# A change to a kernel

A Trainium2 kernel in raw Bass. Each change is traced through the code before it is run; then its result is given, and at the end why.

## The inputs

From the reference program:

~~~python
D_MODEL = 1024
BATCH = 1
SEQ = 256
DEPTH = 1
HEAD_DIM = 64
SWA_HEADS = 8
SWA_KV_HEADS = 2
SWA_WINDOW = 128
SWA_BLOCK = 128
RNN_WIDTH = D_MODEL
RNN_BLOCKS = 16
RNN_BLOCK_WIDTH = RNN_WIDTH // RNN_BLOCKS
RNN_CONV = 4
RGLRU_C = 8.0
MOBA_HEADS = 8
MOBA_BLOCK = 256
MOBA_TOPK = 3
NUM_BUCKETS = 32
MAX_DISTANCE = 2048
D_FF = 2816
FFN_CONV = 3
RMS_EPS = 1e-6
NEG_INF = -1e30
N_BRANCH = 3
SWA_Q = SWA_HEADS * HEAD_DIM
SWA_KV = SWA_KV_HEADS * HEAD_DIM
MOBA_W = MOBA_HEADS * HEAD_DIM
IN_WIDTHS = (SWA_Q, SWA_KV, SWA_KV, RNN_WIDTH, RNN_WIDTH, MOBA_W, MOBA_W, MOBA_W, N_BRANCH * D_MODEL)
IN_OFFSETS = tuple(sum(IN_WIDTHS[:i + 1]) for i in range(len(IN_WIDTHS) - 1))
D_IN = sum(IN_WIDTHS)
D_MIX = SWA_Q + RNN_WIDTH + MOBA_W
DEPTH_2 = 2
CHUNK = 64
MEM_LEN = 256
HEAD_GROUP = 64
A_WIDTH = 384
B_WIDTH = 320
C_WIDTH = 320
MIX_WIDTH = A_WIDTH + B_WIDTH + C_WIDTH
N_MIX_GROUPS = MIX_WIDTH // HEAD_GROUP
C_GROUPS = C_WIDTH // HEAD_GROUP
A_KERNEL = 31
X_HEADS = 4
def setup_inputs(seed=0):
    out = dict(first_inputs(seed))
    for name, value in second_inputs(seed + 1).items():
        if name != "x":
            out[name + "_2"] = value
    return out
def setup_inputs(seed=0):
    import zlib
    import numpy as np
    out = dict(_drawn_inputs(seed))
    spreads = {}
    factors = {'norm_mix': 2.819,
     'qnorm_a': 4.773,
     'knorm_a': 8.0,
     'sinks': 5.302,
     'rnn_conv_b': 4.051,
     'rnn_gate_a_b': 8.0,
     'rnn_gate_x_b': 8.0,
     'qnorm_c': 6.119,
     'knorm_c': 8.0,
     'ffn_conv_b': 4.348,
     'ln_a_g_2': 3.002,
     'ln_a_b_2': 3.082,
     'ln_c_g_2': 3.085,
     'ln_c_b_2': 4.079,
     'norm_x_g_2': 7.356,
     'norm_mem_g_2': 4.947,
     'norm_final_g_2': 8.449,
     'norm_ffn_g_2': 3.677}
    for name, (base, spread) in spreads.items():
        noise = np.random.default_rng([zlib.crc32(name.encode()), seed]).standard_normal(out[name].shape)
        drawn = base * np.exp(spread * noise) if base else spread * noise
        out[name] = __import__('jax').numpy.asarray(drawn.astype(out[name].dtype))
    for name, factor in factors.items():
        out[name] = (out[name] * factor).astype(out[name].dtype)
    return out
~~~

## The kernel

This version passes the check below. Parts that the changes do not touch are left out, as marked.

~~~python
from contextlib import ExitStack
import numpy as np
import concourse.bass as bass
from concourse import mybir
ALU = mybir.AluOpType
ACT = mybir.ActivationFunctionType
F32 = mybir.dt.float32
F32R = mybir.dt.float32r
U32 = mybir.dt.uint32
I32 = mybir.dt.int32
AX_X = mybir.AxisListType.X
P = 128
T = 256
TB = T // P
D = 1024
DC = D // P
HD = 64
NHEAD = 16
FF = 2816
FC = FF // P
# ... lines 21 to 28 left out
RAW = 6
RING = 4
SPLIT = 3
BAND = 384
BAND_ROWS = 32
# ... lines 34 to 39 stand in the diff
LAST_PARTS = (0, 2, 1, 3)
TOKEN_PARTS = (0, 2, 1, 3)
# ... lines 42 to 52 left out
VROW = {}
_at = 0
for _n, _r in VEC:
    VROW[_n] = _at
    _at += _r
N_VEC = _at
# ... lines 59 to 65 left out
N_VEC_DMAS = vec_dmas()
N_VEC0_DMAS = sum(VROW[name] < P for name, _ in VEC)
# ... lines 68 to 73 stand in the diff
    bucket = np.where(dist < 16, dist, np.minimum(large, 31))
    out = np.zeros((32, T), np.float32)
    out[bucket, T - 1 - dist] = 1.0
    return out
def plan(w):
    groups = []
    def rows(src, k0, n):
        return src[k0 * P:(k0 + n) * P, :]
    def dense(stage, src, cols, reader, kchunks=DC, k0=0):
# ... lines 83 to 92 left out
    mods = iter(range(24))
    def modulator(n=1):
# ... lines 95 to 104 stand in the diff
    dense("qa", w_in, [(QA + 256, 256)], "act")
    dense("ka", w_in, [(KA, 64), (KA, 64), (KA + 64, 64), (KA + 64, 64)], "act")
# ... lines 107 to 161 left out
def build_program(nc, w, onehot, out, bias_dram):
    groups = plan(w)
    first_slot, at = [], 0
# ... lines 165 to 168 left out
    stage_groups = {}
    for g, (stage, _, _) in enumerate(groups):
        stage_groups.setdefault(stage, []).append(g)
    order, pair_seq, reads_at = [], {}, {}
# ... lines 173 to 179 left out
    landed_at, total, size_of, plain_no, split_no, slot_of = {}, [0] * RAW, {}, {}, {}, []
# ... lines 181 to 203 left out
    n_split = len(split_no)
    bands = nc.dram_tensor("bias_bands", (NHEAD, BAND_ROWS, BAND), F32).ap()
# ... lines 206 to 212 stand in the diff
        return RING + k % RAW if k % RAW < RAW - RING else (ring_no + k % RAW - (RAW - RING)) % RING
    ctx = ExitStack()
    with ctx:
        def sb(name, shape, dt=F32):
            return ctx.enter_context(nc.sbuf_tensor(name, shape, dt))
        sems = {}
        def sem(name):
            if name not in sems:
                sems[name] = ctx.enter_context(nc.semaphore(name))
            return sems[name]
# ... lines 223 to 225 left out
        xT = sb("xT", [P, DC, T])
        hh = sb("hh", [P, DC, T], F32R)
        hl = sb("hl", [P, DC, T], F32R)
        with nc.sbuf_tensor("opf", [P, 2, 24 * T], F32) as opf:
            pass
        oph = sb("oph", [P, 24, T], F32R)
        opl = sb("opl", [P, 24, T], F32R)
        work = sb("work", [P, DC, T])
        arena = sb("arena", [P, 5888])
        vec = sb("vec", [P, N_VEC])
# ... lines 236 to 239 left out
        cact = sb("cact", [P, DC])
        rt = sb("rt", [P, T])
        ident = sb("ident", [P, P])
        ones = sb("ones", [P, P])
# ... lines 244 to 246 left out
        consts = sb("consts", [P, 4])
        small = sb("small", [P, 2, 8])
        pair = ctx.enter_context(nc.psum_tensor("pair", [P, PAIRS, 2, 512], F32))
        misc = ctx.enter_context(nc.psum_tensor("misc", [P, 4, 512], F32))
# ... lines 251 to 263 left out
        def aview(at, *shape):
            size = int(np.prod(shape))
            v = arena[:, at:at + size]
            if len(shape) == 1:
                return v
            names = "abc"[:len(shape)]
            return v.rearrange(f"p ({' '.join(names)}) -> p {' '.join(names)}",
                               **{k: s for k, s in zip(names, shape)})
# ... lines 272 to 300 left out
                .rearrange("p (m t) -> p m t", m=2)
        mrg = aview(0, 2, 2, T)
# ... lines 303 to 308 stand in the diff
        prod = aview(2048 + 858 + 768, 3, T + 2)
        vb = aview(2048 + 858 + 768 + 774, 3, T)
        sgm = aview(5216, 2, T)
# ... lines 312 to 316 left out
        gb = aview(5216, 3, P)
# ... lines 318 to 324 stand in the diff
        x_acc = aview(0, TB, D)
        final_gain = aview(2048, D)
        token_root, token_rs = tiny[:, 4, 0:2], tiny[:, 5, 0:2]
# ... lines 328 to 335 left out
        h_hi = [ohf[:, 2 * D + b * 512:2 * D + (b + 1) * 512] for b in range(2)]
        h_lo = [olf[:, 2 * D + b * 512:2 * D + (b + 1) * 512] for b in range(2)]
# ... lines 338 to 344 left out
        def mod_bank(a, b):
            return misc[:, 2, 384 + a:384 + b]
        def summed(i):
            return arena[:, 4096:4096 + T] if i == dve_no[21] else macc[:, i % 2]
# ... lines 349 to 357 left out
        def _(sp):
# ... lines 359 to 362 left out
            for _, slots, _ in groups:
                for parts, _ in slots:
                    if plain_no.get(n) in LATE_SPARE:
                        sp.wait_ge(sem("merged_f"), 4)
                    elif freed_by[n] is not None:
# ... lines 368 to 376 stand in the diff
                        sp.dma_start(dst[:, c0:c0 + nc_, at_:at_ + width],
                                     src.rearrange("(c p) m -> p c m", p=P)[:, :, col:col + width])\
# ... lines 379 to 381 left out
            def source(e, k):
                j, r = (0, k) if k < 4 else ((k - 4) // 6 + 1, (k - 4) % 6)
                if j < JE and r < 4:
                    src = (wg, wu)[r // 2][e, (r % 2) * 512:(r % 2 + 1) * 512, j * 512:(j + 1) * 512]
                    return src.rearrange("(c p) m -> p c m", p=P), 512
                half = r - 4 if j < JE else r
                row = (j - 1) * 512 + half * 256
                return wd[e, row:row + 256, :].rearrange("(c p) m -> p c m", p=P), D
            def load(E, e, k):
                r = moe_raw(k)
                sp.wait_ge(sem("lo_ready"), E * MOE_SLOTS + (n_split + k - RAW + 1))
                src, width = source(e, k % MOE_SLOTS)
# ... lines 394 to 422 left out
            def link(ins):
                st["chain"] += 1
                ins.then_inc(sem("pool_chain"), 1)
                pool.wait_ge(sem("pool_chain"), st["chain"])
# ... lines 427 to 482 left out
            pool.wait_ge(sem("mod_summed"), 1)
# ... lines 484 to 500 left out
                pool.wait_ge(sem("dve_read"), reads_at[stage_groups[("down", "down2")[l]][-1]])
                link(pool.memset(yap[:, :, 0:30], 0.0))
                pool.memset(prod[:, :, 0:2], 0.0).then_inc(sem("mix_padded"), 1)
                pool.wait_ge(sem("h_lo"), DC * (NORM[f"mix{l}"] + 1))
# ... lines 505 to 520 left out
            pool.wait_ge(sem("h_lo"), DC * (NORM["x1"] + 1))
# ... lines 522 to 532 left out
        def _(act):
            st = {"hi": 0}
            def ahead(i):
                while st["hi"] <= min(i, n_split - 1):
                    i_, n = st["hi"], slot_of[st["hi"]]
                    st["hi"] += 1
                    act.wait_ge(sem(f"landed{raw_of(n)}"), landed_at[n])
                    if i_ >= SPLIT:
                        act.wait_ge(sem("slot_used"), i_ - SPLIT + 1)
                    size = size_of[n]
                    act.copy(whi[:, i_ % SPLIT, 0:size], raw[:, raw_of(n), 0:size]).then_inc(sem("hi_ready"), 1)
            def ahead_of(g, n=2):
                ahead(split_no[first_slot[g]] + n)
            def group(g):
                last = first_slot[g] + len(groups[g][1]) - 1
                ahead(split_no[last] + 2)
                act.wait_ge(sem("slot_used"), split_no[last] + 1)
                return pair[:, pair_seq[g] % PAIRS, :, 0:T]
            def norm(name, src, after, shift=None):
                k = NORM[name]
                for j in range(4):
                    g = stage_groups[after][j]
                    ahead(split_no[first_slot[g]] + len(groups[g][1]) + 1)
                    act.wait_ge(sem("dve_read"), reads_at[g])
                    act.activation(work[:, 2 * j:2 * j + 2, :], src[:, 2 * j:2 * j + 2, :], ACT.Square).then_inc(sem("sq_ready"), 1)
                act.wait_ge(sem("squares_summed"), SUMS.index(name) + 1)
                act.activation(rt[:], misc[:, 0, 0:T], ACT.Sqrt, bias=consts[:, 0:1], scale=1.0 / D)\
# ... lines 560 to 569 stand in the diff
                        act.activation(hh[:, c], work[:, c], ACT.Identity, bias=mod[:, shift + c:shift + c + 1])\
                            .then_inc(sem("h_hi"), 1)
            act.wait_ge(sem("c_landed"), 16)
            act.activation(cact[:], cact[:], ACT.Silu).then_inc(sem("c_ready"), 1)
            for j in range(4):
                act.wait_ge(sem("x_turned"), j + 1)
                act.copy(xT[:, 2 * j:2 * j + 2, :], banks[:, j, :].rearrange("p (c t) -> p c t", c=2)).then_inc(sem("x_copied"), 1)
                act.wait_ge(sem("x_copied"), j + 1)
                act.activation(start_sq[:, 2 * j:2 * j + 2, :], xT[:, 2 * j:2 * j + 2, :], ACT.Square).then_inc(sem("sq_ready"), 1)
            def row_copy(i):
                act.wait_ge(sem("mod_direct"), i + 1)
                act.copy(mod_row(i)[1], mod_row(i)[0]).then_inc(sem("mod_row"), 1)
            row_copy(0)
            row_copy(1)
            act.wait_ge(sem("squares_summed"), 1)
            act.activation(rt[:], misc[:, 0, 0:T], ACT.Sqrt, bias=consts[:, 0:1], scale=1.0 / D)\
                .then_inc(sem("root_ready"), 1)
# ... lines 587 to 600 left out
            def gates(t):
                act.wait_ge(sem("rnn_gates"), t + 1)
                act.activation(xrp[:, t, 3:3 + T], misc[:, 1 + 2 * (t % 2), 0:T], ACT.Sigmoid,
                               bias=vec[:, VROW["rnn_gate_a_b"] + t:VROW["rnn_gate_a_b"] + t + 1]).then_inc(sem("rnn_r"), 1)
                act.activation(work[:, t], misc[:, 1 + 2 * (t % 2), T:2 * T], ACT.Sigmoid,
                               bias=vec[:, VROW["rnn_gate_x_b"] + t:VROW["rnn_gate_x_b"] + t + 1]).then_inc(sem("rnn_i"), 1)
# ... lines 607 to 661 left out
                .then_inc(sem("root_ready"), 1)
# ... lines 663 to 721 left out
                    act.wait_ge(sem("dve_read"), reads_at[ups[j - 1]])
# ... lines 723 to 726 left out
            for l in range(2):
# ... lines 728 to 731 left out
                        act.wait_ge(sem("dve_read"), reads_at[stage_groups[f"mixa{l}"][0]])
# ... lines 733 to 747 left out
                for c in range(DC):
                    act.wait_ge(sem("mem_turned"), 4 * l + c // 2 + 1)
                    act.activation(oph[:, c], misc[:, c // 2, (c % 2) * T:(c % 2 + 1) * T], ACT.Copy,
                                   scale=vec[:, mg + c:mg + c + 1]).then_inc(sem("mem_hi"), 1)
# ... lines 752 to 768 left out
                act.wait_ge(sem("squares_summed"), SUMS.index(f"v{l}") + 1)
                act.activation(rt[:], misc[:, 1, 0:T], ACT.Sqrt, bias=consts[:, 0:1], scale=1.0 / 320).then_inc(sem("root_ready"), 1)
# ... lines 771 to 782 left out
                act.wait_ge(sem("squares_summed"), SUMS.index(f"a{l}") + 1)
                act.activation(rt[:], misc[:, 1, 0:T], ACT.Sqrt, bias=consts[:, 0:1], scale=1.0 / 384).then_inc(sem("root_ready"), 1)
                la = VROW["ln_a_b_2"] + 3 * l
                for t in range(3):
                    act.wait_ge(sem("a_scaled"), 3 * l + t + 1)
                    act.activation(y8[:, t], y8[:, t], ACT.Silu, bias=vec[:, la + t:la + t + 1]).then_inc(sem("a_done"), 1)
                act.wait_ge(sem("a_done"), 3 * (l + 1))
                act.wait_ge(sem("bc_done"), 6 * (l + 1))
                act.activation(work[:], y8, ACT.Square).then_inc(sem("mix_sq"), 1)
                values(1)
                act.wait_ge(sem("squares_summed"), SUMS.index(f"y{l}") + 1)
                act.activation(rt[:], misc[:, 0, 0:T], ACT.Sqrt, bias=consts[:, 0:1], scale=1.0 / 64)\
                    .then_inc(sem("root_ready"), 1)
                values(2)
                for c in range(DC):
# ... lines 798 to 807 stand in the diff
                    act.wait_ge(sem("x_negmax"), 4 * l + h + 1)
                    if h >= 2:
# ... lines 810 to 816 stand in the diff
                xexp(0)
                for h in range(4):
# ... lines 819 to 822 left out
                    act.copy(queries[0][:, 2 * h:2 * h + 2, :], misc[:, 2 + h % 2, :].rearrange("p (a b) -> p a b", a=2))\
                        .then_inc(sem("x_pt_sb"), 1)
                    if h >= 1:
# ... lines 826 to 842 stand in the diff
                act.wait_ge(sem("slot_used"), E * MOE_SLOTS + (n_split + k - SPLIT + 1))
                act.copy(whi[:, q, :], raw[:, r, :]).then_inc(sem("hi_ready"), 1)
            for j, g in enumerate(stage_groups["xo1"]):
                ahead(split_no[first_slot[g]] + 2)
                act.wait_ge(sem("dve_read"), reads_at[g])
                for c in (2 * j, 2 * j + 1):
                    gain_at = VROW["norm_ffn_g_2"] + DC + c
                    act.activation(work[:, c], xT[:, c], ACT.Copy, scale=vec[:, gain_at:gain_at + 1]).then_inc(sem("h_scaled"), 1)
                act.activation(router_sq[:, 2 * j:2 * j + 2, :], xT[:, 2 * j:2 * j + 2, :], ACT.Square).then_inc(sem("sq_ready"), 1)
                if j in (1, 2):
                    moe_hi(0, j - 1)
            act.wait_ge(sem("squares_summed"), SUMS.index("ffn1") + 1)
            act.activation(token_root, misc[:, 0:2, 0], ACT.Sqrt, bias=consts[:, 0:1], scale=1.0 / D).then_inc(sem("root_ready"), 1)
# ... lines 856 to 858 left out
            for n, q in enumerate(TOKEN_PARTS):
                act.wait_ge(sem("hn_turned"), n + 1)
                act.activation(hn_hi[:, q // 2, (q % 2) * 512:(q % 2 + 1) * 512], banks[:, n, :], ACT.Copy,
                               scale=token_rs[:, q // 2:q // 2 + 1]).then_inc(sem("h_hi"), 1)
# ... lines 863 to 927 left out
            for n, q in enumerate(LAST_PARTS):
                act.wait_ge(sem("moe_added"), n + 1)
                act.activation(work[:, 2 * n:2 * n + 2, :].rearrange("p a b -> p (a b)"), x_acc[:, q // 2, (q % 2) * 512:(q % 2 + 1) * 512],
                               ACT.Square, accum_out=tiny[:, 6, n:n + 1]).then_inc(sem("fin_sq"), 1)
                if n == 1:
                    act.wait_ge(sem("fin_sq"), 2)
                    act.activation(tiny[:, 7, 0:2], tiny[:, 6, 0:2], ACT.Identity, bias=consts[:, 0:1], scale=1.0 / D)\
                        .then_inc(sem("fin_sq"), 1)
            act.wait_ge(sem("fin_sq"), 5)
            for i in range(TB):
                act.activation(token_root[:, i:i + 1], tiny[:, 6, 2 + i:3 + i], ACT.Sqrt, bias=tiny[:, 7, i:i + 1], scale=1.0 / D)\
                    .then_inc(sem("root_ready"), 1)
            act.wait_ge(sem("h_scaled"), DC * (NORM["ffn1"] + 1) + 3)
            for m in range(2):
                act.activation(x_acc[:, 0, m * 512:(m + 1) * 512], work[:, 4 * m:4 * m + 2, :].rearrange("p a b -> p (a b)"), ACT.Copy,
                               scale=token_rs[:, 0:1]).then_inc(sem("x_copied"), 1)
        @block.tensor
        def _(pe):
            def three(out_, w_hi, w_lo, x_hi, x_lo, start, stop, weights_move=False):
                for i, (a, b) in enumerate(((w_hi, x_hi), (w_hi, x_lo), (w_lo, x_hi))):
                    lhs, rhs = (b, a) if weights_move else (a, b)
                    ins = pe.matmul(out_, lhs, rhs, start=start and i == 0, stop=stop and i == 2)
                return ins
            def free_pair(g):
                q = pair_seq[g]
# ... lines 953 to 958 stand in the diff
                slots = groups[g][1]
                done = 0
                for k, (_, nch) in enumerate(slots):
                    n = first_slot[g] + k
                    i = split_no[n]
                    pe.wait_ge(sem("lo_ready"), i + 1)
                    halves = [(m, c) for m in range(2) for c in range(nch)]
                    if each_chunk is not None:
                        halves = [(m, c) for c in range(nch) for m in range(2)]
                    for m, c in halves:
                        x = chunk0 + done + c
                        if each_chunk is not None and m == 0:
                            pe.wait_ge(*each_chunk(x))
                        wh, wl = whi[:, i % SPLIT, c * 256:(c + 1) * 256], wlo[:, i % SPLIT, c * 256:(c + 1) * 256]
                        start, stop = done + c == 0, k == len(slots) - 1 and c == nch - 1
                        if weights_move:
                            tok = slice(m * P, (m + 1) * P)
                            ins = three(pair[:, q, m, 0:width], wh[:, 0:width], wl[:, 0:width], xh[:, x, tok],
# ... lines 977 to 983 stand in the diff
                pe.wait_ge(sem("mod_summed"), dve_no[j] + 1)
                for m in range(2):
                    ins = pe.matmul(mod_bank(2 * j + m, 2 * j + m + 1), summed(dve_no[j])[:, m * P:(m + 1) * P], ones[:, 0:1],
                                    start=True, stop=True)
                ins.then_inc(sem("mod_columns"), 1)
            def mod_product(j):
                n, i = mod_slots[j], pe_no[j]
# ... lines 991 to 1005 stand in the diff
                for c in (2 * j, 2 * j + 1):
                    ins = pe.matmul(misc[:, 0, 0:T], ones[:], squares[:, c], start=(c == 0), stop=(c == DC - 1))
                if j == 3:
                    ins.then_inc(sem("squares_summed"), 1)
            def into_norm(stage, name, xh, xl, **how):
                each = how.pop("each_chunk", None)
                for j, g in enumerate(stage_groups[stage]):
# ... lines 1013 to 1019 stand in the diff
            pe.wait_ge(sem("x_landed"), 16)
# ... lines 1021 to 1044 left out
            pe.wait_ge(sem("root_ready"), 1)
# ... lines 1046 to 1166 left out
            for l in range(2):
# ... lines 1168 to 1203 left out
                for g in range(5):
                    dst = misc[:, 0, g * P:(g + 1) * P] if g < 4 else misc[:, 1, 0:P]
# ... lines 1206 to 1224 left out
                ins.then_inc(sem("squares_summed"), 1)
# ... lines 1226 to 1230 left out
                ins.then_inc(sem("squares_summed"), 1)
                values(2)
                pe.wait_ge(sem("y_rs"), l + 1)
                for c in range(DC):
                    rows = slice(32 * (c // 4), 32 * (c // 4) + 32)
                    ins = pe.matmul(misc[:, c // 2, (c % 2) * T:(c % 2 + 1) * T], spread[rows, (c % 4) * P:(c % 4 + 1) * P],
                                    rt[rows, :], start=True, stop=True)
# ... lines 1238 to 1247 stand in the diff
                    for i in range(TB):
                        for c in range(2):
                            q_hi, q_lo = [q[:, 2 * h + c, i * P:(i + 1) * P] for q in queries]
# ... lines 1251 to 1253 left out
                pe.wait_ge(sem("dve_read"), reads_at[stage_groups[f"xq{l}"][-1]])
                x_scores(0)
                x_scores(1)
                for h in range(4):
# ... lines 1258 to 1271 left out
                    for dt in range(2):
                        for mc in range(2):
                            v_hi, v_lo = [v[:, mc, h * T + dt * P:h * T + (dt + 1) * P] for v in values_at]
                            p_hi, p_lo = [p[:, 2 * h + mc, :] for p in queries]
                            ins = three(x_bank(l, h)[:, dt * T:(dt + 1) * T], v_hi, v_lo, p_hi, p_lo, mc == 0, mc == 1)
                    ins.then_inc(sem("x_o"), 1)
# ... lines 1278 to 1287 stand in the diff
                                        start=(c == 0), stop=(c == DC - 1))
                if j == 3:
                    ins.then_inc(sem("logits_done"), 1)
                pe.wait_ge(sem("sq_ready"), 4 * NORM["ffn1"] + j + 1)
# ... lines 1292 to 1295 left out
                if j == 3:
                    ins.then_inc(sem("squares_summed"), 1)
# ... lines 1298 to 1329 left out
                        pe.wait_ge(sem("h_lo"), DC * NORM["ffn1"] + 2 * (b // 2) + 2)
# ... lines 1331 to 1430 left out
        def _(dve):
            st = {"lo": 0, "chain": 0}
            def link(ins):
                st["chain"] += 1
                ins.then_inc(sem("dve_chain"), 1)
                dve.wait_ge(sem("dve_chain"), st["chain"])
            def ahead(i):
                while st["lo"] <= min(i, n_split - 1):
                    i_, n = st["lo"], slot_of[st["lo"]]
                    st["lo"] += 1
                    dve.wait_ge(sem("hi_ready"), i_ + 1)
                    size = size_of[n]
                    dve.tensor_tensor(wlo[:, i_ % SPLIT, 0:size], raw[:, raw_of(n), 0:size],
                                      whi[:, i_ % SPLIT, 0:size].bitcast(F32), ALU.subtract).then_inc(sem("lo_ready"), 1)
            def ahead_of(g, n=2):
                ahead(split_no[first_slot[g]] + n)
            def group(g):
                last = first_slot[g] + len(groups[g][1]) - 1
                ahead(split_no[last] + 2)
                dve.wait_ge(sem("slot_used"), split_no[last] + 1)
                return pair[:, pair_seq[g] % PAIRS, :, 0:T]
            def col(name, i):
                return vec[:, VROW[name] + i:VROW[name] + i + 1]
            def low(dst, src, hi, name):
                dve.tensor_tensor(dst, src, hi.bitcast(F32), ALU.subtract).then_inc(sem(name), 1)
            def norm(name, src, gains, shift=None):
                k = NORM[name]
                if name != "mix":
                    dve.wait_ge(sem("root_ready"), ROOTS.index(name) + 1)
                    link(dve.reciprocal(rt[:], rt[:]))
                def scaled(c):
                    dve.scalar_tensor_tensor(work[:, c], src[:, c], gains(c), rt[:], ALU.mult, ALU.mult)\
                        .then_inc(sem("h_scaled"), 1)
                def lowered(c):
                    dve.wait_ge(sem("h_hi"), DC * k + c + 1)
                    if shift is None:
                        low(hl[:, c], work[:, c], hh[:, c], "h_lo")
                    else:
                        dve.scalar_tensor_tensor(hl[:, c], work[:, c], mod[:, shift + c:shift + c + 1],
# ... lines 1470 to 1489 stand in the diff
                        link(ins)
                    else:
                        ins.then_inc(sem("mod_summed"), 1)
            def add_modulated(g, j, gate):
# ... lines 1494 to 1497 left out
                ins.then_inc(sem("dve_read"), 1)
            dve.memset(stage_rows, 0.0).then_inc(sem("rows_cleared"), 1)
            link(dve.memset(brow, NEG))
            dve.wait_ge(sem("c_ready"), 1)
# ... lines 1502 to 1513 stand in the diff
                a, b = 2 * j0, 2 * j1
                link(dve.tensor_tensor(mod[:, a:b], vec[:, bm + a:bm + b], mod_bank(a, b), ALU.add))
# ... lines 1516 to 1605 left out
            dve.wait_ge(sem("root_ready"), ROOTS.index("qk") + 1)
# ... lines 1607 to 1645 left out
                    .then_inc(sem("dve_read"), 1)
# ... lines 1647 to 1649 left out
                dve.wait_ge(sem("dve_read"), reads_at[stage_groups["branch_a"][j]])
# ... lines 1651 to 1687 left out
                dve.wait_ge(sem("dve_read"), reads_at[g])
# ... lines 1689 to 1711 left out
                                ins.then_inc(sem("dve_read"), 1)
                            elif m == 1:
                                link(ins)
                    dve.wait_ge(sem("dve_read"), reads_at[ups[j]])
# ... lines 1716 to 1733 left out
            def add_plain(g, j):
                ps = group(g)
                dve.tensor_tensor(xT[:, 2 * j:2 * j + 2, :], ps, xT[:, 2 * j:2 * j + 2, :], ALU.add).then_inc(sem("dve_read"), 1)
            for l in range(2):
# ... lines 1738 to 1742 left out
                    dve.tensor_tensor(yap[:, t, 30:30 + T], ps[:, 0], sgm[:, t % 2], ALU.mult).then_inc(sem("dve_read"), 1)
                dve.wait_ge(sem("dve_read"), reads_at[g])
# ... lines 1745 to 1773 left out
                dve.tensor_tensor(prod[:, 0:2, 2:2 + T], ps, cg[:, 0:2, :], ALU.mult).then_inc(sem("dve_read"), 1)
# ... lines 1775 to 1778 left out
                dve.tensor_tensor(prod[0:64, 2, 2:2 + T], ps[0:64, 0], cg[0:64, 2, :], ALU.mult).then_inc(sem("dve_read"), 1)
# ... lines 1780 to 1794 left out
                dve.wait_ge(sem("root_ready"), ROOTS.index(f"v{l}") + 1)
# ... lines 1796 to 1809 left out
                dve.wait_ge(sem("dve_read"), reads_at[stage_groups[f"mix_binuv{l}"][0]])
# ... lines 1811 to 1830 left out
                dve.wait_ge(sem("root_ready"), ROOTS.index(f"a{l}") + 1)
# ... lines 1832 to 1836 left out
                dve.wait_ge(sem("root_ready"), ROOTS.index(f"y{l}") + 1)
                dve.reciprocal(rt[:], rt[:]).then_inc(sem("y_rs"), 1)
# ... lines 1839 to 1843 left out
                for c in range(DC):
                    dve.wait_ge(sem("y_hi"), DC * l + c + 1)
                    low(hl[:, c], work[:, c], hh[:, c], "y_lo")
# ... lines 1847 to 1863 stand in the diff
                        "xo_lo")
                x_max(0)
                for h in range(4):
# ... lines 1867 to 1869 left out
                    dve.wait_ge(sem("x_exp"), 2 * (4 * l + h + 1))
                    link(dve.reciprocal(small[:, b, 6:8], small[:, b, 4:6]))
                    for i in range(TB):
                        dve.tensor_scalar(xp[:, b, i], xp[:, b, i], small[:, b, 6 + i:7 + i], None, ALU.mult).then_inc(sem("x_p"), 1)
# ... lines 1874 to 1877 left out
                        x_out_low(h - 1)
# ... lines 1879 to 1901 stand in the diff
            link(dve.tensor_copy(logit[:], misc[:, 2:4, 0:NE]))
# ... lines 1903 to 1906 left out
            dve.wait_ge(sem("root_ready"), ROOTS.index("ffn1") + 1)
            link(dve.reciprocal(token_rs, token_root))
            dve.tensor_tensor(topw[:, :, 0], topw[:, :, 0], token_rs, ALU.mult).then_inc(sem("top_gap"), 1)
# ... lines 1910 to 1925 left out
                dve.wait_ge(sem("h_hi"), DC * NORM["ffn1"] + n + 1)
                dve.scalar_tensor_tensor(hn_lo[part], banks[:, n, :], token_rs[:, q // 2:q // 2 + 1], hn_hi[part].bitcast(F32),
                                         ALU.mult, ALU.subtract).then_inc(sem("h_lo"), 1)
# ... lines 1929 to 2042 left out
            for m in range(2):
                dve.wait_ge(sem("moe_added"), 2 * m + 1)
                dve.wait_ge(sem("fin_sq"), 1 + 3 * m)
                dve.tensor_tensor(work[:, 4 * m:4 * m + 2, :].rearrange("p a b -> p (a b)"), x_acc[:, 0, m * 512:(m + 1) * 512],
                                  final_gain[:, m * 512:(m + 1) * 512], ALU.mult).then_inc(sem("h_scaled"), 1)
            dve.wait_ge(sem("root_ready"), len(ROOTS) + 2)
            dve.reciprocal(token_rs, token_root).then_inc(sem("h_scaled"), 1)
            dve.wait_ge(sem("h_scaled"), DC * (NORM["ffn1"] + 1) + 3)
            for m in range(2):
                cols = slice(m * 512, (m + 1) * 512)
                dve.scalar_tensor_tensor(x_acc[:, 1, cols], x_acc[:, 1, cols], token_rs[:, 1:2], final_gain[:, cols], ALU.mult, ALU.mult)\
                    .then_inc(sem("fin_scaled"), 1)
_INS = ['x', 'c', 'w_mod', 'b_mod', 'norm_mix', 'norm_ffn', 'w_in', 'qnorm_a', 'knorm_a', 'sinks', 'rnn_conv_w',
# ... lines 2056 to 2080 left out
~~~

## The check

Each version is built for the chip and then run in the instruction-level simulator with its race detector on. The run must end, and the outputs must be finite and agree with the reference within bounds. A version can fail by a data race, a semaphore race, a deadlock, NaN or inf, wrong values, a read of memory that it has not written, or a refusal by the build. The simulator fills memory that was never written with NaN and refuses most reads of bytes that still belong to an earlier tile.

## Change 1, to the kernel above

~~~diff
--- before.py
+++ after.py
@@ -34,6 +34,8 @@
 LATE_MODS = (20, 22, 23)
 SPARE_MODS = {0: RING, 1: RING + 1, 21: RING, 22: RING + 1, 23: RING}
 LATE_SPARE = (21, 22)
+SHARED_MOD = 7
+SHARED_AT = 4
 PAIRS = 2
 MOE_SLOTS = 6 * JE
 SCATTER_AT = (1, 2, 5, 6)
@@ -68,6 +70,7 @@
 SUMS = ["mix", "ffn"] + [f"{k}{l}" for l in range(2) for k in ("mix", "v", "a", "y", "x", "ffn")]
 ROOTS = SUMS[:1] + ["qk"] + SUMS[1:]
 NORM = {"mix": 0, "ffn": 1, "mix0": 2, "x0": 3, "ffn0": 4, "mix1": 5, "x1": 6, "ffn1": 7}
+SCALED = {"mix": 0, "ffn": 1, "mix0": 2, "mix1": 3, "ffn1": 4}
 def bucket_onehot():
     dist = np.arange(T)
     large = 16 + (np.log(np.maximum(dist, 1).astype(np.float32) / 16) / np.float32(np.log(2048 / 16)) * 16).astype(np.int32)
@@ -95,10 +98,9 @@
         for _ in range(n):
             j = next(mods)
             dense("mod", w["w_mod"][0], [(j * 256, 256)], None)
-    modulator(7)
+    modulator(8)
     for j in range(4):
         dense("xr", w_in, [(XR + j * 256, 256)], "act")
-        modulator(j == 0)
     for j in range(4):
         dense("yr", w_in, [(YR + j * 256, 256)], "act")
     dense("qa", w_in, [(QA, 256)], "act")
@@ -206,7 +208,7 @@
     mod_slots = [first_slot[g] for g in stage_groups["mod"]]
     mod_on_pe = (0, 2, 5, 7, *LATE_MODS)
     pe_no = {j: i for i, j in enumerate(mod_on_pe)}
-    dve_mods = [j for j in range(24) if j not in mod_on_pe]
+    dve_mods = [j for j in range(24) if j not in mod_on_pe or j == SHARED_MOD]
     dve_no = {j: i for i, j in enumerate(dve_mods)}
     column_no = {j: i for i, j in enumerate([1, 3, 4, 0, 2, 5, 6, 7, *range(8, 24)])}
     def moe_raw(k):
@@ -303,6 +305,8 @@
         acc = aview(0, 3, 2, T)
         sg = aview(1536, 3, T)
         uf = aview(2304, 3, T)
+        gate_n = aview(0, 3, T)
+        down_n = aview(768, 2, T)
         y8 = aview(0, DC, T)
         yap = aview(2048, 3, T + 30)
         cg = aview(2048 + 858, 3, T)
@@ -318,7 +322,11 @@
         sq3 = cg
         m_tok = work[:, :, :].rearrange("p a b -> p (a b)").rearrange("p (i d) -> p i d", i=TB)
         m_sq = oph[:, 0:8, :].rearrange("p a b -> p (a b)").rearrange("p (i d) -> p i d", i=TB)
-        queries, keys_at = [b[:, 0:8, :] for b in (oph, opl)], [b[:, 8:16, :] for b in (oph, opl)]
+        xin, keys_at = [b[:, 0:8, :] for b in (oph, opl)], [b[:, 8:16, :] for b in (oph, opl)]
+        queries = [hh, hl]
+        fin = [b[:, 16:24, :] for b in (oph, opl)]
+        def up2_out(k, j):
+            return (oph, opl)[k][:, j] if j < 16 else (hh, hl)[k][:, j - 16]
         values_at = [b[:, 16:24, :].rearrange("p a b -> p (a b)").rearrange("p (i d) -> p i d", i=TB) for b in (oph, opl)]
         xp = aview(0, 2, 2, T)
         router_sq = aview(1024, DC, T)
@@ -368,9 +376,9 @@
                         j = plain_no.get(freed_by[n])
                         if j is None:
                             sp.wait_ge(sem("lo_ready"), split_no[freed_by[n]] + 1)
-                        elif j in pe_no:
+                        if j in pe_no:
                             sp.wait_ge(sem("mod_direct"), pe_no[j] + 1)
-                        else:
+                        if j in dve_no:
                             sp.wait_ge(sem("mod_summed"), dve_no[j] + 1)
                     dst = raw[:, raw_of(n), :].rearrange("p (c m) -> p c m", m=256)
                     for src, c0, nc_, col, width, at_ in parts:
@@ -560,10 +568,20 @@
                     .then_inc(sem("root_ready"), 1)
                 if name != "ffn1":
                     high(name, shift)
+            def split_high(src, after, dst, gain_at):
+                for j in range(4):
+                    g = stage_groups[after][j]
+                    ahead(split_no[first_slot[g]] + len(groups[g][1]) + 1)
+                    act.wait_ge(sem("dve_read"), reads_at[g])
+                    for c in (2 * j, 2 * j + 1):
+                        act.activation(dst[:, c], src[:, c], ACT.Copy, scale=vec[:, gain_at + c:gain_at + c + 1]).then_inc(sem("h_hi"), 1)
+                    act.activation(work[:, 2 * j:2 * j + 2, :], src[:, 2 * j:2 * j + 2, :], ACT.Square).then_inc(sem("sq_ready"), 1)
             def high(name, shift=None):
-                k = NORM[name]
+                k = SCALED[name]
                 for c in range(DC):
                     act.wait_ge(sem("h_scaled"), DC * k + c + 1)
+                    if name == "mix" and c == 1:
+                        ahead_of(stage_groups["xr"][0], 1)
                     if shift is None:
                         act.copy(hh[:, c], work[:, c]).then_inc(sem("h_hi"), 1)
                     else:
@@ -798,10 +816,14 @@
                     act.wait_ge(sem("y_scaled"), DC * l + c + 1)
                     act.copy(hh[:, c], work[:, c]).then_inc(sem("y_hi"), 1)
                 values(3)
-                norm(f"x{l}", xT, f"mixout{l}")
+                split_high(xT, f"mixout{l}", xin[0], VROW["norm_x_g_2"] + DC * l)
                 for j, g in enumerate(stage_groups[f"xq{l}"]):
                     ps = group(g)
                     act.copy(queries[0][:, 2 * j:2 * j + 2, :], ps).then_inc(sem("kvq_hi"), 1)
+                    if j == 1:
+                        act.wait_ge(sem("squares_summed"), SUMS.index(f"x{l}") + 1)
+                        act.activation(token_root, misc[:, 2:4, 0], ACT.Sqrt, bias=consts[:, 0:1], scale=1.0 / D)\
+                            .then_inc(sem("root_ready"), 1)
                 ahead_of(stage_groups[f"xo{l}"][0])
                 def xexp(h):
                     b = h % 2
@@ -810,7 +832,7 @@
                         act.wait_ge(sem("x_pt"), 4 * l + h - 1)
                     for i in range(TB):
                         act.activation(xp[:, b, i], misc[:, b, i * T:(i + 1) * T], ACT.Exp, bias=small[:, b, 2 + i:3 + i],
-                                       scale=1.0 / 16, accum_out=small[:, b, 4 + i:5 + i]).then_inc(sem("x_exp"), 1)
+                                       scale=token_rs[:, i:i + 1], accum_out=small[:, b, 4 + i:5 + i]).then_inc(sem("x_exp"), 1)
                 def x_out(h):
                     act.wait_ge(sem("x_o"), 4 * l + h + 1)
                     act.copy(hh[:, 2 * h:2 * h + 2, :], x_bank(l, h).rearrange("p (a b) -> p a b", a=2)).then_inc(sem("xo_hi"), 1)
@@ -826,17 +848,20 @@
                         x_out(h - 1)
                 x_out(3)
                 if l == 0:
-                    norm("ffn0", xT, "xo0")
+                    split_high(xT, "xo0", fin[0], VROW["norm_ffn_g_2"])
+                    act.wait_ge(sem("squares_summed"), SUMS.index("ffn0") + 1)
+                    act.activation(rt[:], misc[:, 0, 0:T], ACT.Sqrt, bias=consts[:, 0:1], scale=1.0 / D).then_inc(sem("root_ready"), 1)
                     ups2 = stage_groups["up2"]
                     for j in range(FC + 1):
                         if j < FC:
-                            ps = group(ups2[j])
+                            ahead_of(ups2[j], 2)
                             if j >= 3:
                                 act.wait_ge(sem("dve_read"), reads_at[ups2[j - 3]])
-                            act.activation(sg[:, j % 3], ps[:, 0], ACT.Silu).then_inc(sem("up2_silu"), 1)
+                            act.wait_ge(sem("up2_gate"), j + 1)
+                            act.activation(sg[:, j % 3], gate_n[:, j % 3], ACT.Silu).then_inc(sem("up2_silu"), 1)
                         if j >= 1:
                             act.wait_ge(sem("dve_read"), reads_at[ups2[j - 1]])
-                            act.copy(oph[:, j - 1], uf[:, (j - 1) % 3]).then_inc(sem("u2_hi"), 1)
+                            act.copy(up2_out(0, j - 1), uf[:, (j - 1) % 3]).then_inc(sem("u2_hi"), 1)
             def moe_hi(E, k):
                 r, q = moe_raw(k), (n_split + k) % SPLIT
                 act.wait_ge(sem(f"landed{r}"), E * (16 * JE) + (total[r] + 16 * (k // RAW + 1)))
@@ -953,6 +978,8 @@
                 if q >= PAIRS:
                     before = order[q - PAIRS]
                     pe.wait_ge(sem(f"{groups[before][2]}_read"), reads_at[before])
+            def operand(x, c):
+                return x(c) if callable(x) else x[:, c]
             def dense_group(g, xh, xl, weights_move=False, width=256, chunk0=0, each_chunk=None):
                 free_pair(g)
                 q = pair_seq[g] % PAIRS
@@ -977,7 +1004,7 @@
                                         xl[:, x, tok], start, stop, True)
                         else:
                             col = slice(m * P, (m + 1) * P)
-                            ins = three(pair[:, q, m, 0:T], wh[:, col], wl[:, col], xh[:, x], xl[:, x], start, stop)
+                            ins = three(pair[:, q, m, 0:T], wh[:, col], wl[:, col], operand(xh, x), operand(xl, x), start, stop)
                     ins.then_inc(sem("slot_used"), 1)
                     done += nch
             def mod_columns(j):
@@ -991,15 +1018,21 @@
                 if i < 4:
                     pe.wait_ge(sem("x_copied"), i + 1)
                 pe.wait_ge(sem(f"landed{raw_of(n)}"), landed_at[n])
-                for c in range(DC):
+                chunks = SHARED_AT if j == SHARED_MOD else DC
+                for c in range(chunks):
                     ins = pe.matmul(mod_row(i)[0], cact[:, c:c + 1], raw[:, raw_of(n), c * 256:(c + 1) * 256],
-                                    start=(c == 0), stop=(c == DC - 1))
+                                    start=(c == 0), stop=(c == chunks - 1))
                 ins.then_inc(sem("mod_direct"), 1)
             def mod_turned(j):
                 pe.wait_ge(sem("mod_row"), pe_no[j] + 1)
+                if j == SHARED_MOD:
+                    pe.wait_ge(sem("mod_summed"), dve_no[j] + 1)
                 for m in range(2):
+                    if j == SHARED_MOD:
+                        pe.matmul(mod_bank(2 * j + m, 2 * j + m + 1), summed(dve_no[j])[:, m * P:(m + 1) * P], ones[:, 0:1],
+                                  start=True, stop=False)
                     ins = pe.matmul(mod_bank(2 * j + m, 2 * j + m + 1), mod_row(pe_no[j])[1][:, m * P:(m + 1) * P], ones[0:1, 0:1],
-                                    start=True, stop=True)
+                                    start=j != SHARED_MOD, stop=True)
                 ins.then_inc(sem("mod_columns"), 1)
             def sums(k, j, squares=work):
                 pe.wait_ge(sem("sq_ready"), 4 * k + j + 1)
@@ -1013,7 +1046,16 @@
                     dense_group(g, xh, xl, each_chunk=each if j == 0 else None, **how)
                     if j >= 1:
                         sums(NORM[name], j - 1)
-                sums(NORM[name], 3)
+                if name != "ffn0":
+                    sums(NORM[name], 3)
+            def token_sums(k, j):
+                pe.wait_ge(sem("sq_ready"), 4 * k + j + 1)
+                for c in (2 * j, 2 * j + 1):
+                    for i in range(TB):
+                        ins = pe.matmul(misc[:, 2 + i, 0:1], work[:, c, i * P:(i + 1) * P], ones[:, 0:1],
+                                        start=(c == 0), stop=(c == DC - 1))
+                if j == 3:
+                    ins.then_inc(sem("squares_summed"), 1)
             def h_chunk(k):
                 return lambda c: (sem("h_lo"), DC * k + c + 1)
             pe.wait_ge(sem("consts_ready"), 1)
@@ -1238,10 +1280,14 @@
                     if c % 2:
                         ins.then_inc(sem("y_spread"), 1)
                 values(3)
-                into_norm(f"mixout{l}", f"x{l}", hh, hl, each_chunk=lambda c: (sem("y_lo"), DC * l + c + 1))
                 k1 = NORM[f"x{l}"]
+                for i, g in enumerate(stage_groups[f"mixout{l}"]):
+                    dense_group(g, hh, hl, each_chunk=(lambda c: (sem("y_lo"), DC * l + c + 1)) if i == 0 else None)
                 for i, g in enumerate(stage_groups[f"xq{l}"]):
-                    dense_group(g, hh, hl, each_chunk=h_chunk(k1) if i == 0 else None)
+                    dense_group(g, *xin, each_chunk=h_chunk(k1) if i == 0 else None)
+                    if i == 0:
+                        for j in range(4):
+                            token_sums(k1, j)
                 def x_scores(h):
                     if h >= 2:
                         pe.wait_ge(sem("x_exp"), 2 * (4 * l + h - 1))
@@ -1278,10 +1324,13 @@
                 if l == 0:
                     into_norm("xo0", "ffn0", hh, hl, each_chunk=lambda c: (sem("xo_lo"), c // 2 + 1))
                     for i, g in enumerate(stage_groups["up2"]):
-                        dense_group(g, hh, hl, each_chunk=h_chunk(NORM["ffn0"]) if i == 0 else None)
-                    into_norm("down2", "mix1", oph, opl, each_chunk=lambda c: (sem("u2_lo"), c + 1))
+                        dense_group(g, *fin, each_chunk=h_chunk(NORM["ffn0"]) if i == 0 else None)
+                        if i == 0:
+                            sums(NORM["ffn0"], 3)
+                    into_norm("down2", "mix1", lambda c: up2_out(0, c), lambda c: up2_out(1, c),
+                              each_chunk=lambda c: (sem("u2_lo"), c + 1))
             def routed(j):
-                pe.wait_ge(sem("h_scaled"), DC * NORM["ffn1"] + 2 * j + 2)
+                pe.wait_ge(sem("h_scaled"), DC * SCALED["ffn1"] + 2 * j + 2)
                 for c in (2 * j, 2 * j + 1):
                     for i in range(TB):
                         ins = pe.matmul(misc[:, 2 + i, 0:NE], work[:, c, i * P:(i + 1) * P], rw[:, c, :],
@@ -1470,20 +1519,28 @@
                                                  hh[:, c].bitcast(F32), ALU.add, ALU.subtract).then_inc(sem("h_lo"), 1)
                 for c in range(DC):
                     scaled(c)
+                    if name == "mix" and c == 1:
+                        ahead_of(stage_groups["xr"][0], 0)
                     if c >= 1 and name != "ffn1":
                         lowered(c - 1)
                 if name != "ffn1":
                     lowered(DC - 1)
+            def split_low(k, src, pair_no, hi, dst, gain_at):
+                for c in (2 * pair_no, 2 * pair_no + 1):
+                    dve.wait_ge(sem("h_hi"), DC * k + c + 1)
+                    dve.scalar_tensor_tensor(dst[:, c], src[:, c], vec[:, gain_at + c:gain_at + c + 1], hi[:, c].bitcast(F32),
+                                             ALU.mult, ALU.subtract).then_inc(sem("h_lo"), 1)
             def mod_slot(j):
                 n = mod_slots[j]
                 dve.wait_ge(sem(f"landed{raw_of(n)}"), landed_at[n])
                 i = dve_no[j]
                 if i >= 2:
                     dve.wait_ge(sem("mod_columns"), column_no[dve_mods[i - 2]] + 1)
-                for c in range(DC):
+                first = SHARED_AT if j == SHARED_MOD else 0
+                for c in range(first, DC):
                     row = raw[:, raw_of(n), c * 256:(c + 1) * 256]
-                    if c == 0:
-                        ins = dve.tensor_scalar(summed(i), row, cact[:, 0:1], None, ALU.mult)
+                    if c == first:
+                        ins = dve.tensor_scalar(summed(i), row, cact[:, c:c + 1], None, ALU.mult)
                     else:
                         ins = dve.scalar_tensor_tensor(summed(i), row, cact[:, c:c + 1], summed(i), ALU.mult, ALU.add)
                     if c < DC - 1:
@@ -1502,12 +1559,12 @@
             mod_slot(1)
             mod_slot(3)
             mod_slot(4)
+            mod_slot(6)
+            mod_slot(SHARED_MOD)
             dve.wait_ge(sem("pe_start"), 1)
             dve.tensor_copy(vec[:, 0:P], misc[:, 1, 0:P]).then_inc(sem("vec_ready"), 1)
             dve.wait_ge(sem("root_ready"), 1)
             link(dve.reciprocal(rt[:], rt[:]))
-            mod_slot(6)
-            ahead_of(stage_groups["xr"][0], 0)
             bm = VROW["b_mod"]
             def modulation(j0, j1):
                 dve.wait_ge(sem("mod_columns"), j1)
@@ -1847,17 +1904,21 @@
                 memory_low("xv", 3)
                 for j, g in enumerate(stage_groups[f"mixout{l}"]):
                     add_plain(g, j)
-                norm(f"x{l}", xT, lambda c: col("norm_x_g_2", DC * l + c))
+                    split_low(NORM[f"x{l}"], xT, j, xin[0], xin[1], VROW["norm_x_g_2"] + DC * l)
                 for j, g in enumerate(stage_groups[f"xq{l}"]):
                     ps = group(g)
                     dve.wait_ge(sem("kvq_hi"), 12 * l + 8 + j + 1)
                     low(queries[1][:, 2 * j:2 * j + 2, :], ps, queries[0][:, 2 * j:2 * j + 2, :], "dve_read")
+                dve.wait_ge(sem("root_ready"), ROOTS.index(f"x{l}") + 1)
+                link(dve.reciprocal(token_rs, token_root))
+                link(dve.tensor_scalar(token_rs, token_rs, 1.0 / 16, None, ALU.mult))
                 ahead_of(stage_groups[f"xo{l}"][0])
                 def x_max(h):
                     b = h % 2
                     dve.wait_ge(sem("x_scores"), 4 * l + h + 1)
                     link(dve.tensor_reduce(small[:, b, 0:2], misc[:, b, :].rearrange("p (i m) -> p i m", i=TB), AX_X, ALU.max))
-                    dve.tensor_scalar(small[:, b, 2:4], small[:, b, 0:2], -1.0 / 16, None, ALU.mult).then_inc(sem("x_negmax"), 1)
+                    dve.scalar_tensor_tensor(small[:, b, 2:4], small[:, b, 0:2], -1.0, token_rs, ALU.mult, ALU.mult)\
+                        .then_inc(sem("x_negmax"), 1)
                 def x_out_low(h):
                     dve.wait_ge(sem("xo_hi"), 4 * l + h + 1)
                     low(hl[:, 2 * h:2 * h + 2, :], x_bank(l, h).rearrange("p (a b) -> p a b", a=2), hh[:, 2 * h:2 * h + 2, :],
@@ -1879,23 +1940,33 @@
                 x_out_low(3)
                 for j, g in enumerate(stage_groups[f"xo{l}"]):
                     add_plain(g, j)
+                    if l == 0:
+                        split_low(NORM["ffn0"], xT, j, fin[0], fin[1], VROW["norm_ffn_g_2"])
                     if l == 1 and j in (1, 2):
                         moe_lo(0, j - 1)
                 if l == 0:
-                    norm("ffn0", xT, lambda c: col("norm_ffn_g_2", c))
+                    dve.wait_ge(sem("root_ready"), ROOTS.index("ffn0") + 1)
+                    link(dve.reciprocal(rt[:], rt[:]))
                     ups2 = stage_groups["up2"]
                     for j in range(FC + 1):
                         if j < FC:
                             ps = group(ups2[j])
+                            if j >= 3:
+                                dve.wait_ge(sem("up2_silu"), j - 2)
+                            dve.tensor_tensor(gate_n[:, j % 3], ps[:, 0], rt[:], ALU.mult).then_inc(sem("up2_gate"), 1)
+                        if j >= 1:
+                            dve.wait_ge(sem("u2_hi"), j)
+                            low(up2_out(1, j - 1), uf[:, (j - 1) % 3], up2_out(0, j - 1), "u2_lo")
+                        if j < FC:
                             dve.wait_ge(sem("up2_silu"), j + 1)
                             if j >= 3:
                                 dve.wait_ge(sem("u2_lo"), j - 2)
                             dve.tensor_tensor(uf[:, j % 3], ps[:, 1], sg[:, j % 3], ALU.mult).then_inc(sem("dve_read"), 1)
-                        if j >= 1:
-                            dve.wait_ge(sem("u2_hi"), j)
-                            low(opl[:, j - 1], uf[:, (j - 1) % 3], oph[:, j - 1], "u2_lo")
                     for j, g in enumerate(stage_groups["down2"]):
-                        add_plain(g, j)
+                        ps = group(g)
+                        link(dve.tensor_tensor(down_n, ps, rt[:].unsqueeze(1).to_broadcast([P, 2, T]), ALU.mult))
+                        dve.tensor_tensor(xT[:, 2 * j:2 * j + 2, :], down_n, xT[:, 2 * j:2 * j + 2, :], ALU.add)\
+                            .then_inc(sem("dve_read"), 1)
             ahead(n_split - 1)
             dve.wait_ge(sem("moe_consts"), 3)
             dve.wait_ge(sem("logits_done"), 1)
~~~

### Trace

1. The hunks in order.
 - Constants: `SHARED_MOD = 7`, `SHARED_AT = 4`, and a new table `SCALED` = mix 0, ffn 1, mix0 2, mix1 3, ffn1 4.
 - Plan: `modulator(8)` replaces seven plus one after the first `xr` group.
 - `dve_mods` gains 7, so `dve_no` shifts for later slots.
 - Views: `gate_n`, `down_n` in the arena; `xin` takes the first eight chunks of `oph`/`opl`; `queries` become `hh`/`hl`; `fin` is chunks 16 to 23; `up2_out` is new.
 - SP: two independent `if`s wait on `mod_direct` and `mod_summed`.
 - ACT: `split_high` is added; `high` counts with `SCALED`; the `x{l}` and `ffn0` norms are replaced; exp takes `scale=token_rs`; up2 reads `gate_n`.
 - PE: `operand`, split mod 7, `token_sums` into `misc` banks 2 and 3, moved last `ffn0` sums, `routed` on `SCALED`.
 - DVE: `split_low`, split mod 7, moved mod slots, replaced norms, the late normalisation in up2 and down2.

2. Mod 7. ACT, PE and DVE share the slot. PE runs chunks 0 to 3 with `stop=(c == chunks - 1)`; DVE runs `range(first, DC)` = 4 to 7, starting with `tensor_scalar` at c = 4, linking c = 4, 5, 6 and raising `mod_summed` at c = 7. `mod_turned` waits for both and adds two products in one column, `start=True, stop=False` then `start=False, stop=True`. Each PE matmul without the first flag adds where the bit is set, as the Trainium skill's PSUM page puts it, so the column holds the sum. Is the raw slot freed too early? SP now runs `if j in pe_no` and `if j in dve_no`, so for 7 it waits for both readers. For `j is None` neither test holds. That closes.

3. The moved DVE slots. `dve_mods` begins 1, 3, 4, 6, 7. `mod_slot(6)` has i = 3 and waits `mod_columns` >= `column_no[3] + 1` = 2; `mod_slot(7)` has i = 4 and waits for `column_no[4] + 1` = 3. Both now stand before `vec_ready`. Whether PE issues columns 1, 3 and 4 before waiting on something that DVE has still to give rests on lines 1021 to 1044, which are left out. This stays open.

4. The attention input. Does `xin` clash with live data? `split_high` writes `oph` 0 to 7 after `dve_read` of `mixout`; `keys_at` is 8 to 15 and `values_at` 16 to 23, so no overlap. `split_low` waits `h_hi` >= 8k + c + 1. For x0, k = 3: the first wait is 25, and mix, ffn and mix0 gave 24, so the first copy meets it. The last of x0 is 32. ffn0, k = 4, takes 33 to 40. The `h_hi` and `h_lo` totals remain eight per norm up to x1, so pool's `h_lo` wait on `NORM["x1"]` keeps its sense.

5. Queries in `hh`. ACT writes `queries[0]` after `group(g)`, whose `slot_used` wait follows the whole of `mixout` on PE, the last reader of `hh`. Later, `x_out(h)` overwrites `hh` chunks 2h and 2h+1 after `x_o` reaches 4l + h + 1; those chunks held the probabilities that this matmul read. The other heads' chunks differ. That is ordered.

6. `token_sums`. Bank 2 and bank 3 take column 0 for i = 0, 1. At j = 0 each has c = 0 with `start`; at j = 3, c = 7 has `stop`, and `squares_summed` rises once. ACT reads `misc[:, 2:4, 0]` after that wait. The next write of those banks, the turned probabilities, comes after `x_exp`, which follows `x_negmax`, which needs `token_rs`, which needs `root_ready`. The read is ordered. `token_rs` reaches exp through `x_negmax`, so its value is there and its bytes are written. The scale is a [P, 1] pointer on ACT, which the skill's ScalarE page allows.

7. up2. j = 0: DVE forms `gate_n[:, 0]`, raises `up2_gate` to 1; ACT waits for 1, raises `up2_silu` to 1; DVE waits for 1 and writes `uf`. j = 1: DVE forms the gate first, then waits `u2_hi` >= 1; ACT copies `uf` for j - 1 = 0 after its own silu of j = 1, which `up2_gate` = 2 permits. So no circle. j = 21 is the last product; at j = 22 only the low part of 21 goes to `hl[:, 5]`. Outputs 16 to 21 land in `hh` 0 to 5, whose last readers, `xo0`, ended before. `fin` at 16 to 23 is untouched by outputs 0 to 15. `down2` then multiplies by `rt`, which is right because the second factor is linear in the row scale.

8. Now the counter that lost increments. `h_scaled` rises in DVE's `scaled(c)`, once for each chunk of each `norm` call. Removed here are `norm(f"x{l}", ...)` for l = 0 and l = 1, and `norm("ffn0", ...)`: 3 × 8 = 24 increments. Do the replacements raise it? `split_high` raises `h_hi` and `sq_ready`; `split_low` raises `h_lo`. Neither raises `h_scaled`. The remaining calls are mix, ffn, mix0, mix1, 32 in all, and ACT's `xo1` loop adds 8 for ffn1: 40.

9. The changed waits agree: `routed(j)` waits 8 × 4 + 2j + 2, which is 34 at j = 0 and 40 at j = 3. `high` for mix1 waits 25 to 32. Are there others? At the end of ACT stands an untouched `act.wait_ge(sem("h_scaled"), DC * (NORM["ffn1"] + 1) + 3)`: 8 × 8 + 3 = 67. The diff does not touch it, and `NORM["ffn1"]` is still 7. The same line stands in DVE.

10. What can still arrive? DVE's last loop adds 2, m = 0 and m = 1, and `dve.reciprocal(token_rs, token_root).then_inc(sem("h_scaled"), 1)` adds 1. That makes 43. Before the change it was 64 + 2 + 1 = 67, exactly the constant, so no spare increments from unseen lines covered the gap; the diff adds none either. The wait for 67 needs 24 more than ever come.

11. ACT stops before its two `x_copied` copies, DVE before its `scalar_tensor_tensor` into `x_acc[:, 1, ...]` and its `fin_scaled` increments. Both engines sit at a wait with nothing left to issue elsewhere that raises the semaphore. The output stores that depend on them cannot complete.

12. Could something earlier fail first? Steps 4 to 7 found orders for the new accesses; step 3's open point would itself be a hang. The certain fault is the stale target of 67 on both engines, so the forecast is a run that reaches the final scaling and hangs there.

Verdict before the run: it deadlocks (chance of passing: 3 in 100).

### Result

The version deadlocked.

~~~text
DeadlockException: Deadlock detected!
simulate(): machine quiescent with 9 timeline(s) still parked — deadlock:
  The program has branches, so an instruction said to be still to come may never run.
  Core 0: DVE is stuck at I-24838 (TensorScalarPtr, kernel.py:2124): h_scaled (Sem150) is 43 and must be >= 67. Everything found on this core that adds to it has run; DVE I-24836 (Reciprocal, kernel.py:2120) is the last in program order.
  Core 0: ACT is stuck at I-5028 (Activation, kernel.py:967): h_scaled (Sem150) is 43 and must be >= 67. Everything found on this core that adds to it has run; DVE I-24836 (Reciprocal, kernel.py:2120) is the last in program order.
  Core 0: PL is stuck at I-24855 (EventSemaphore, just after kernel.py:539): barrier_Pool_Activation_PE_DVE_SP_gather (Sem96) is 1 and must be >= 4. SP I-24852 (Drain, just after kernel.py:426) would add 1, but comes 5 instructions after I-1269, where SP is stuck; 2 more instructions would add to it.
  Core 0: PE is stuck at I-24849 (EventSemaphore, just after kernel.py:1392): barrier_Pool_Activation_PE_DVE_SP_release (Sem97) is 0 and must be >= 1. PL I-24856 (EventSemaphore) would add 4, but comes 1 instruction after I-24855, where PL is stuck.
  Core 0: SP is stuck at I-1269 (DMACopy, kernel.py:426): x_copied 
~~~

## Trying a fix

Steps 8 to 10 found this fault: ACT and DVE wait for `h_scaled` >= 67 where it ends at 43, the 24 increments of three removed norms missing. A repair has to take both targets from `SCALED`, as `routed` does: 8 × 5 + 3 = 43. The message's last line is cut.

~~~diff
--- before.py
+++ after.py
@@ -963,5 +963,5 @@
                 act.activation(token_root[:, i:i + 1], tiny[:, 6, 2 + i:3 + i], ACT.Sqrt, bias=tiny[:, 7, i:i + 1], scale=1.0 / D)\
                     .then_inc(sem("root_ready"), 1)
-            act.wait_ge(sem("h_scaled"), DC * (NORM["ffn1"] + 1) + 3)
+            act.wait_ge(sem("h_scaled"), DC * (SCALED["ffn1"] + 1) + 3)
             for m in range(2):
                 act.activation(x_acc[:, 0, m * 512:(m + 1) * 512], work[:, 4 * m:4 * m + 2, :].rearrange("p a b -> p (a b)"), ACT.Copy,
@@ -2119,5 +2119,5 @@
             dve.wait_ge(sem("root_ready"), len(ROOTS) + 2)
             dve.reciprocal(token_rs, token_root).then_inc(sem("h_scaled"), 1)
-            dve.wait_ge(sem("h_scaled"), DC * (NORM["ffn1"] + 1) + 3)
+            dve.wait_ge(sem("h_scaled"), DC * (SCALED["ffn1"] + 1) + 3)
             for m in range(2):
                 cols = slice(m * 512, (m + 1) * 512)
~~~

Both targets become 43, which the count reaches only when the two gain products and the reciprocal of `token_root` have finished, so each wait still covers all its producers. No increment moves. The run already passed every earlier wait, which leaves the last scaling, the stores and the comparison with the reference. A value error in the late normalisation that the hang hid is the remaining risk, and it looks small. Chance of passing: 90 in 100.

The patched version passed the check.

The run confirms that a target of 43 lets both engines finish and that the outputs agree with the reference; it was not run on a chip. The patch cures the fault: the target is the full count, so ACT and DVE still wait for both gain products and the reciprocal. It adds no order and gives up no part of the change. No printed `h_scaled` wait still counts with `NORM`. Neither edit was tested alone.

## Why change 1 failed

The rule that decides the case follows from the code: a cumulative wait ends only if the increments left in the program reach its target. Before the change, every entry of `NORM` stood for eight increments of `h_scaled`, so its index gave the right total. `SCALED` now lists the norms that still raise it. A chip would hang too: the Trainium skill's page on debugging hangs lists unsatisfiable semaphore waits as a cause.

The trace in hindsight. Steps 8 to 10 decided it, and their count holds.

Three side statements are false. Step 2 says "ACT, PE and DVE share the slot"; the raw slot of mod 7 is read by PE and DVE, while ACT's `row_copy` reads `mod_row`. Step 7 says "at j = 22 only the low part of 21"; at j = 22 ACT also copies the high part of 21 to `hh[:, 5]`. Step 10 says "DVE's last loop adds 2"; the loop that adds 2 is the one before the reciprocal, and DVE's last loop raises `fin_scaled`, so the total is unchanged.

Step 3 rested on left-out lines. The failing run got past those DVE slots to the final scaling, and the patched version passed, so the moved `mod_slot` calls did not hang in the simulator. Step 12 named that doubt as a possible hang, and the patched version does not have it.

To carry over. When a change adds or removes calls that raise a cumulative semaphore, recount its total and recompute every later wait on it, including waits on other engines and at the kernel's tail that the diff does not touch.
